# A change to a kernel

A Trainium2 kernel in raw Bass. Each change is traced through the code before it is run; then its result is given, and at the end why.

## The inputs

From the reference program:

~~~python
D_MODEL = 1024
BATCH = 1
SEQ = 256
DEPTH = 1
DEC_BATCH = 8
DEC_SEQ = 1
PAST_LEN = 2048
PAGE_SIZE = 128
D_MIX = D_MODEL
DA = D_MIX // 2
H_A = 8
BH = DA // H_A
DB = D_MIX - DA
H_B = 4
DV = DB // H_B
DK = DV // 2
GATE_RANK = 16
GATE_TAU = 16.0
GLA_CHUNK = 64
CONV_W = 4
C_RG = 8.0
IN_COLS = 2 * DA + 2 * H_B * DK + 2 * DB + GATE_RANK
N_EXPERTS = 32
TOP_K = 4
D_FF = D_MODEL
SWIGLU_ALPHA = 1.702
SWIGLU_LIMIT = 7.0
MOE_BLOCK = 128
N_META = 16
EPS = 1e-6
kernel_name = 'hymba_rglru_gla_moe_step'
_drawn_inputs = setup_inputs
def setup_inputs(seed: int = 0) -> dict:
    key = jax.random.key(seed)
    ks = iter(jax.random.split(key, 40))
    nrm = lambda shape, scale: scale * jax.random.normal(next(ks), shape, jnp.float32)
    a_base = jax.random.uniform(next(ks), (DEPTH, DA), jnp.float32, 0.9, 0.999) ** (1.0 / C_RG)
    lam = jnp.log(a_base) - jnp.log1p(-a_base)
    return {
        'x_prompt': nrm((BATCH, SEQ, D_MODEL), 1.0),
        'x_sample': nrm((DEC_BATCH, DEC_SEQ, D_MODEL), 1.0),
        'state_conv': nrm((DEPTH, DEC_BATCH, CONV_W - 1, DA), 1.0),
        'state_lru': nrm((DEPTH, DEC_BATCH, DA), 0.5),
        'state_gla': nrm((DEPTH, DEC_BATCH, H_B, DK, DV), 0.5),
        'meta': nrm((N_META, D_MODEL), 1.0),
        'g_mix': 1.0 + nrm((DEPTH, D_MODEL), 0.02),
        'w_in': nrm((DEPTH, D_MODEL, IN_COLS), D_MODEL ** -0.5),
        'conv_w': nrm((DEPTH, CONV_W, DA), CONV_W ** -0.5),
        'conv_b': nrm((DEPTH, DA), 0.02),
        'w_rg_a': nrm((DEPTH, H_A, BH, BH), BH ** -0.5),
        'b_rg_a': nrm((DEPTH, DA), 0.02),
        'w_rg_x': nrm((DEPTH, H_A, BH, BH), BH ** -0.5),
        'b_rg_x': nrm((DEPTH, DA), 0.02),
        'lam': lam,
        'gn_a': 1.0 + nrm((DEPTH, DA), 0.02),
        'w_gate_up': nrm((DEPTH, GATE_RANK, H_B * DK), GATE_RANK ** -0.5),
        'b_gate': nrm((DEPTH, H_B * DK), 0.1),
        'gn_b': 1.0 + nrm((DEPTH, DV), 0.02),
        'w_out': nrm((DEPTH, D_MIX, D_MODEL), D_MIX ** -0.5),
        'g_ffn': 1.0 + nrm((DEPTH, D_MODEL), 0.02),
        'w_router': nrm((DEPTH, D_MODEL, N_EXPERTS), D_MODEL ** -0.5),
        'b_router': nrm((DEPTH, N_EXPERTS), 0.01),
        'w_gu': nrm((DEPTH, N_EXPERTS, D_MODEL, 2 * D_FF), D_MODEL ** -0.5),
        'b_gu': nrm((DEPTH, N_EXPERTS, 2 * D_FF), 0.02),
        'w_down': nrm((DEPTH, N_EXPERTS, D_FF, D_MODEL), D_FF ** -0.5),
        'b_down': nrm((DEPTH, N_EXPERTS, D_MODEL), 0.02),
        'g_final': 1.0 + nrm((D_MODEL,), 0.02),
    }
def setup_inputs(seed=0):
    import zlib
    import numpy as np
    out = dict(_drawn_inputs(seed))
    spreads = {}
    factors = {'b_rg_a': 5.676, 'b_rg_x': 4.087, 'b_gu': 6.325, 'b_down': 7.29, 'g_final': 3.073}
    for name, (base, spread) in spreads.items():
        noise = np.random.default_rng([zlib.crc32(name.encode()), seed]).standard_normal(out[name].shape)
        drawn = base * np.exp(spread * noise) if base else spread * noise
        out[name] = __import__('jax').numpy.asarray(drawn.astype(out[name].dtype))
    for name, factor in factors.items():
        out[name] = (out[name] * factor).astype(out[name].dtype)
    return out
~~~

## The kernel

This version passes the check below. Parts that the changes do not touch are left out, as marked.

~~~python
import concourse.bass as bass
from concourse import mybir
from contextlib import ExitStack
def hybrid_layer_kernel(nc, A, O):
    fp32 = mybir.dt.float32
    f32r = mybir.dt.float32r
    i32 = mybir.dt.int32
    ALU = mybir.AluOpType
    ACT = mybir.ActivationFunctionType
    AX = mybir.AxisListType
    P = 128
    NM = A["meta"].shape[0]
    SEQ, D = A["x_prompt"].shape[1:]
    NB = A["x_sample"].shape[0]
    TP = NM + SEQ
    NT = TP + NB
    DA = A["state_lru"].shape[2]
    HB, DK, DV = A["state_gla"].shape[2:]
    GR = A["w_gate_up"].shape[1]
    NE, FF = A["w_gu"].shape[1], A["w_down"].shape[2]
    EPS = 1e-6
    CH = 64
    SB = 16
    NCH = SEQ // CH
    NSB = CH // SB
    KD = D // P
    MA = DA // P
    HP = HB // 2
    TC = 3
    TL = NT - 2 * P
    NF = 2 * FF // P
    C_RG, TAU, TOPK = 8.0, 16.0, 4
    ALPHA, LIMIT = 1.702, 7.0
    CLAMP = 40.0
    S = 64
    NV = NE * -(-NT // S)
    NPIECE = 12
    NATIVE = (2, 9)
    GU = list(range(8))
    DN = list(range(8, 12))
    split_gu = [p for p in GU if p not in NATIVE]
    split_dn = [p for p in DN if p not in NATIVE]
    ring_slot = {(p, q): 2 * (n % 2) + q for n, p in enumerate(split_gu + split_dn) for q in range(2)}
    assert len(split_gu + split_dn) % 2 == 0
    TURNS = len(split_gu) % 2 == 1
    def order(p, n, ahead=True, q=1):
        ng, nd = 2 * len(split_gu), 2 * len(split_dn)
        if p in GU:
            before = 0 if isinstance(n, int) and n == 0 else n * (ng + nd) - nd
            return before + 2 * split_gu.index(p) + q + 1
        return (n + 1) * (ng + nd) - nd + (ng if ahead else 0) + 2 * split_dn.index(p) + q + 1
    BY_POOL = [(3, 0), (4, 1), (6, 0)]
    def low_order(p, n, ahead=True, q=1):
        mine = (p, q) in BY_POOL
        gu, dn = ([(a, b) for a in pieces for b in range(2) if ((a, b) in BY_POOL) == mine] for pieces in (split_gu, split_dn))
        if p in GU:
            before = 0 if isinstance(n, int) and n == 0 else n * (len(gu) + len(dn)) - len(dn)
            at = before + gu.index((p, q)) + 1
        else:
            at = (n + 1) * (len(gu) + len(dn)) - len(dn) + (len(gu) if ahead else 0) + dn.index((p, q)) + 1
        return "lo_made_pool" if mine else "lo_made", at
    ctx = ExitStack()
    with ctx:
        sems = {}
        def sem(name):
            if name not in sems:
                sems[name] = ctx.enter_context(nc.semaphore(name))
            return sems[name]
        def sb(stack, name, shape, dt=fp32):
            return stack.enter_context(nc.sbuf_tensor(name, shape, dt))
        raw = sb(ctx, "raw", [P, NPIECE, 2048])
# ... lines 72 to 75 left out
        pv = sb(ctx, "pv", [P, 47])
# ... lines 77 to 79 left out
        small = sb(ctx, "small", [P, 112])
        flag = sb(ctx, "flag", [P, 1], i32)
        G_MIX, CONV_W, CONV_B, BRA, BRX, LAM, GNA, BGATE, GNB = 0, 8, 24, 28, 32, 36, 40, 44, 46
# ... lines 83 to 85 left out
        proj = sb(mx, "proj", [P, 20, NT])
# ... lines 87 to 96 left out
        ringhi = sb(me, "ringhi", [P, 4, 1024], f32r)
# ... lines 98 to 103 left out
        GT = sb(me, "GT", [P, TC * P])
# ... lines 105 to 109 left out
        ps = ctx.enter_context(nc.psum_tensor("ps", [P, 8, 512], fp32))
        def flat(a):
            return a.rearrange("p a n -> p (a n)")
# ... lines 113 to 116 left out
            def __init__(self, ap):
                self.ap, self.at = ap, 0
            def cut(self, *dims):
                n = 1
                for d in dims:
                    n *= d
                got = self.ap[:, self.at:self.at + n]
                self.at += n
                assert self.at <= self.ap.shape[1]
                if len(dims) == 2:
                    got = got.rearrange("p (a b) -> p a b", a=dims[0])
                elif len(dims) == 3:
                    got = got.rearrange("p (a b c) -> p a b c", a=dims[0], b=dims[1])
                return got
        early = Area(flat(raw[:, 4:8, :]))
# ... lines 132 to 140 left out
        PT = early.cut(NCH + 1, HB, CH)
        XW = TP + 3
# ... lines 143 to 152 left out
        VT = second.cut(NCH + 1, HB * DV)
        KT = second.cut(NCH + 1, HB * DK)
# ... lines 155 to 159 left out
        aa, tt = spare[:, 0], spare[:, 1]
        S0 = flat(wv[:, 0])[:, 0:2048].rearrange("p (b a v) -> p b a v", b=NB, a=HP)
        Sn = flat(wv[:, 0])[:, 2048:4096].rearrange("p (b a v) -> p b a v", b=NB, a=HP)
        kflat = kI.rearrange("p a b n -> p (a b n)")
        T2 = kflat[:, 0:MA * NT].rearrange("p (m n) -> p m n", m=MA)
        NO = 3 + NB + 1 + NB
        OT = kflat[:, 1120:1120 + MA * NO].rearrange("p (m n) -> p m n", m=MA)
        OS = kflat[0:NO, 1280:1280 + DA]
        T3 = early.ap[:, 1808:1808 + MA * NT].rearrange("p (m n) -> p m n", m=MA)
        eS = small[:, 24:24 + HP * NB].rearrange("p (a b) -> p a b", a=HP)
        qS = [small[:, n:n + HP * NB].rearrange("p (a b) -> p a b", a=HP) for n in (40, 93)]
        qE = [qE, ta]
        eb = small[:, 56:56 + HP * (NCH + 1)].rearrange("p (a c) -> p a c", a=HP)
        eps = small[:, 110:111]
        ssq, rstd = small[:, 0:3], small[:, 4:7]
        nsp8, la0, la1, la2 = (small[:, 8 + 4 * n:12 + 4 * n] for n in range(4))
        WA = flat(tt)[:, 0:MA * P].rearrange("p (m n) -> p m n", m=MA)
        WX = flat(tt)[:, MA * P:2 * MA * P].rearrange("p (m n) -> p m n", m=MA)
# ... lines 178 to 192 left out
        GTd = GT[0:NE, :]
        gfin = flat(raw[:, 0:1, :])[:, 0:D]
        yout = flat(raw[:, 1:3, :])[:, 0:TC * D].rearrange("p (c d) -> p c d", c=TC)
        junk = raw[:, 4, 0:D]
        chunks = [(0, NM)] + [(NM + CH * c, CH) for c in range(NCH)]
        rows_of = [P, P, TL]
        x = A["x_prompt"]
        block = ctx.enter_context(nc.Block())
        TILES = [("in_lr", lambda k: wlr[:, k, :], None)]
        for name, w, slot in (("in_qk", wqk, 0), ("in_xa", wxa, 8), ("in_v", wv[:, 0], 4), ("in_ya", wv[:, 1], 12), ("in_g", wv[:, 2], 16)):
            for m in range(4):
                TILES.append((name, (lambda k, w=w, m=m: w[:, k, m * P:(m + 1) * P]), slot + m))
        XA_TILES, V_TILES, YA_TILES, G_TILES = (range(4 * n + 5, 4 * n + 9) for n in range(4))
        BY_DVE = 5
        def evacuator(t):
            return ("proj_dve", t + 1) if t < BY_DVE else ("proj_act", t + 1 - BY_DVE)
        def e_of(i):
            return i if isinstance(i, int) else i % NE
        def by_tile(ap):
            return ap.rearrange("a (r c) -> (a r) c", c=P)
# ... lines 213 to 218 left out
        def _(sp):
            def load(dst, src, name):
                sp.dma_start(dst, src).then_inc(sem(name), 16)
# ... lines 222 to 314 left out
            sp.wait_ge(sem("out_y"), 64)
        def passes(eng, body, load_flag=True):
            body(0)
            body(1)
            with eng.Fori(2, NE) as i:
                body(i)
            eng.wait_ge(sem("flag_ready"), 1)
            over = eng.value_load(flag[0:1, 0:1], min_val=0, max_val=1)
            with eng.If(over):
                with eng.Fori(NE, NV) as i:
                    body(i)
            last = over * (NV - NE) + NE
            body(last, ahead=False)
            body(last + 1, ahead=False, between=False)
            return last
        def lags(i, ahead, between):
            n = i if isinstance(i, int) else NE
            return ahead, between and n >= 1, n >= 2
        def ring_free(eng, p, n, ahead, q):
            turn = (p == split_gu[0] and isinstance(n, int) and n == 1) or (p == split_dn[0] and not ahead)
            at = order(p, n, ahead, q) - (2 if turn and TURNS else 4)
            if not isinstance(at, int) or at > 0:
                eng.wait_ge(sem("split_used"), at)
        def lower(eng, p, n, ahead, q):
            eng.wait_ge(sem("hi_made"), order(p, n, ahead, q))
            ring_free(eng, p, n, ahead, q)
            eng.tensor_tensor(ringlo[:, ring_slot[p, q], :], raw[:, p, q * 1024:(q + 1) * 1024],
                              ringhi[:, ring_slot[p, q], :].bitcast(fp32), ALU.subtract).then_inc(sem(low_order(p, n, ahead, q)[0]), 1)
        @block.gpsimd
        def _(pool):
# ... lines 345 to 356 left out
            pool.iota(slot_no[:, :].rearrange("p (a s) -> p a s", a=2), pattern=[[0, 2], [1, S]], base=0,
                      channel_multiplier=0, allow_small_or_imprecise_dtypes=True).then_inc(sem("slot_no_ready"), 1)
            for m in range(MA):
                for h in range(2):
# ... lines 361 to 371 left out
            def body(i, ahead=True, between=True):
                do_i, do_j, _ = lags(i, ahead, between)
                for p in GU:
                    if do_i:
                        for q in range(2):
                            if (p, q) in BY_POOL:
                                lower(pool, p, i, ahead, q)
                    if p == 3 and do_j:
                        pool.wait_ge(sem("gm_hot"), i)
                        pool.tensor_tensor(Gm[:, :, :], Gm[:, :, :], gate[:, :, bass.ds(i - 1, 1)].broadcast_to([P, TC, 2 * S]),
                                           ALU.mult).then_inc(sem("gm_ready"), 1)
                for p in DN:
                    for q in range(2):
                        if do_j and (p, q) in BY_POOL:
                            lower(pool, p, i - 1, ahead, q)
# ... lines 387 to 389 left out
        def _(act):
            chain = [0]
            def link(ins):
                chain[0] += 1
                ins.then_inc(sem("act_chain"), 1)
                act.wait_ge(sem("act_chain"), chain[0])
# ... lines 396 to 416 left out
            def take(t, function):
                act.wait_ge(sem("proj_done"), t + 1)
                act.activation(proj[:, TILES[t][2], :], ps[:, t % 4, 0:NT], function).then_inc(sem("proj_act"), 1)
            for t in (*XA_TILES, *V_TILES):
                take(t, ACT.Copy)
            for c, (t0, n) in enumerate(chunks):
                act.wait_ge(sem("turned"), c + 1)
                act.activation(VT[0:n, c, :], ps[0:n, 4 + 2 * (c % 2), :], ACT.Copy).then_inc(sem("vt"), 1)
                act.activation(KT[0:n, c, :], ps[0:n, 5 + 2 * (c % 2), 0:HB * DK], ACT.Copy).then_inc(sem("vt"), 1)
            act.wait_ge(sem("vs_turned"), 1)
            act.activation(vs[0:NB, :], ps[0:NB, 6, :], ACT.Copy).then_inc(sem("vs_ready"), 1)
            for t in YA_TILES:
                take(t, ACT.Gelu_apprx_tanh)
            for m in range(MA):
                act.wait_ge(sem("rg_done"), 2 * m + 1)
                act.activation(rr[:, m, :], ps[:, 6, 0:NT], ACT.Sigmoid, bias=pv[:, BRA + m:BRA + m + 1]).then_inc(sem("rg_sig"), 1)
                act.wait_ge(sem("rg_done"), 2 * m + 2)
                act.activation(ii[:, m, :], ps[:, 7, 0:NT], ACT.Sigmoid, bias=pv[:, BRX + m:BRX + m + 1]).then_inc(sem("rg_sig"), 1)
            act.wait_ge(sem("log_a"), 1)
            act.activation(aa, rr, ACT.Exp).then_inc(sem("a_ready"), 1)
# ... lines 437 to 439 left out
            for t in G_TILES:
                take(t, ACT.Silu)
            act.activation(tt, tt, ACT.Sqrt, scale=2.0).then_inc(sem("om_root"), 1)
            act.wait_ge(sem("eps_ready"), 1)
            act.wait_ge(sem("a_sum"), 1)
            act.wait_ge(sem("b_used"), 1)
            link(act.activation(aa[:, 0, :], ps[:, 6, 0:NT], ACT.Ln, scale=1.0 / DA, bias=eps))
            act.activation(aa[:, 0, :], aa[:, 0, :], ACT.Exp, scale=-0.5).then_inc(sem("rstd_a"), 1)
            act.wait_ge(sem("o_done"), 1)
            act.wait_ge(sem("b_used"), 1)
            act.activation(tt, ps[:, 0:HB, 0:NT], ACT.Square).then_inc(sem("o_sq"), 1)
            act.wait_ge(sem("b_sum"), 1)
            link(act.activation(T3, ps[:, 4:8, 0:NT], ACT.Ln, scale=1.0 / DV, bias=eps))
            act.activation(T3, T3, ACT.Exp, scale=-0.5).then_inc(sem("rstd_b"), 1)
            def turn_u2(c):
                for n in (2 * c, 2 * c + 1):
                    act.wait_ge(sem("u2_turned"), n + 1)
                    act.activation(u2T[:, 4 * (n % 2):4 * (n % 2) + 4, c * P:(c + 1) * P],
                                   ps[:, n, :].rearrange("p (k t) -> p k t", k=4), ACT.Copy).then_inc(sem("u2T_ready"), 1)
            for c in range(TC):
                act.wait_ge(sem("h_ready"), 2 * c + 2)
                if c == 0:
                    act.wait_ge(sem("out_mix"), 16 * (1 + NB + 5))
                act.activation(u2[:, c, :], yacc[:, c, :], ACT.Square, accum_out=ssq[:, c:c + 1]).then_inc(sem("ssq"), 1)
                act.wait_ge(sem("var"), c + 2)
                act.activation(rstd[:, c:c + 1], ssq[:, c:c + 1], ACT.Sqrt).then_inc(sem("std"), 1)
                if c >= 1:
                    turn_u2(c - 1)
            for c in range(TC):
                act.wait_ge(sem("u2_ready"), c + 1)
                act.activation(uhi[:, c, :], u2[:, c, :], ACT.Copy).then_inc(sem("uhi_ready"), 1)
            turn_u2(TC - 1)
            act.wait_ge(sem("lg_shift"), 1)
            act.activation(em, em, ACT.Exp).then_inc(sem("lg_exp"), 1)
            act.wait_ge(sem("gd_turned"), 1)
            act.activation(GTd, ps[0:NE, 0, 0:TC * P], ACT.Copy).then_inc(sem("gd_ready"), 1)
            def gathered_rows(n):
                act.wait_ge(sem("gathered"), n + 1)
                act.activation(yS[:, :].rearrange("p (a n) -> p a n", a=2), ps[:, 6:8, :], ACT.Copy).then_inc(sem("xr_ready"), 1)
            def turned_rows(n):
                act.wait_ge(sem("x_turned"), n + 1)
                if not isinstance(n, int) or n >= 1:
                    act.wait_ge(sem("split_used"), order(7, n - 1))
                act.activation(xT[:, :, :], ps[:, 6:8, :].rearrange("p a (k s) -> p (a k) s", k=4), ACT.Copy).then_inc(sem("xT_ready"), 1)
            gathered_rows(0)
            turned_rows(0)
            def body(i, ahead=True, between=True):
                do_i, do_j, do_m = lags(i, ahead, between)
                static = isinstance(i, int)
                def hi(p, n):
                    if p in NATIVE:
                        return
                    act.wait_ge(sem(f"piece_in{p}"), 16 * n + 16)
                    for q in range(2):
                        ring_free(act, p, n, ahead, q)
                        act.activation(ringhi[:, ring_slot[p, q], :], raw[:, p, q * 1024:(q + 1) * 1024], ACT.Copy).then_inc(sem("hi_made"), 1)
                def low_rows(n):
                    if n == 0:
                        act.wait_ge(sem("split_used"), order(7, i))
                        if not static or i >= 1:
                            act.wait_ge(sem("guS_ready"), 2 * i)
                    else:
                        act.wait_ge(sem("guS_ready"), 2 * i + 1)
                    act.activation(xr[0:S, :].rearrange("p (a n) -> p a n", a=2), ps[S:2 * S, 2 * n:2 * n + 2, :], ACT.Copy).then_inc(sem("low_ready"), 1)
                if do_i:
                    hi(0, i)
                if do_m:
                    act.wait_ge(sem("split_used"), order(11, i - 2, do_j))
                    if not static or i >= 3:
                        act.wait_ge(sem("scattered"), 6 * (i - 2))
                    if do_i:
                        act.wait_ge(sem("x_turned"), i + 1)
                    act.activation(yS[:, :].rearrange("p (a n) -> p a n", a=2), ps[:, 4:6, :], ACT.Copy).then_inc(sem("yS_ready"), 1)
                if do_i:
                    hi(1, i)
                if do_m:
                    act.wait_ge(sem("gt_turned"), i - 1)
                    act.activation(GT[:, :], ps[:, 6 if do_i else 0, 0:TC * P], ACT.Copy).then_inc(sem("gt_ready"), 1)
                if do_i:
                    hi(2, i)
                    hi(3, i)
                if do_j:
                    act.wait_ge(sem("clipped"), i)
                    act.activation(sig[:, :], hS[:, 0, :], ACT.Sigmoid, scale=ALPHA).then_inc(sem("sig_ready"), 1)
                if do_i:
                    hi(4, i)
                if do_j:
                    act.wait_ge(sem("acted"), i)
                    if not static or i >= 2:
                        act.wait_ge(sem("split_used"), order(11, i - 2))
                    act.activation(actT[:, :, 0:S], sig[:, :].rearrange("p (k s) -> p k s", k=KD), ACT.Copy).then_inc(sem("act_hi"), 1)
                if do_i:
                    for p in (5, 6, 7):
                        hi(p, i)
                if do_j:
                    hi(8, i - 1)
                if do_i:
                    gathered_rows(i + 1)
                    low_rows(0)
                if do_j:
                    hi(9, i - 1)
                    hi(10, i - 1)
                if do_i:
                    turned_rows(i + 1)
                    low_rows(1)
                if do_j:
                    hi(11, i - 1)
            last = passes(act, body)
            act.wait_ge(sem("added"), 6 * last + 6)
            for c in range(TC):
                act.activation(junk, yacc[:, c, :], ACT.Square, accum_out=ssq[:, c:c + 1]).then_inc(sem("ssq"), 1)
                act.wait_ge(sem("ssq"), 2 * TC + c + 1)
            act.wait_ge(sem("var"), 2 + TC)
            act.activation(rstd, ssq, ACT.Sqrt).then_inc(sem("std"), 1)
        @block.vector
        def _(dve):
            chain = [0]
            def link(*many):
                for ins in many:
                    chain[0] += 1
                    ins.then_inc(sem("dve_chain"), 1)
                dve.wait_ge(sem("dve_chain"), chain[0])
# ... lines 562 to 567 left out
            dve.wait_ge(sem("par_turned"), 1)
            dve.tensor_copy(pv[:, :], ps[:, 0, 0:47]).then_inc(sem("par_ready"), 1)
            dve.tensor_copy(cs, ps[:, 1, 0:MA * 32].rearrange("p (m n) -> p m n", m=MA)).then_inc(sem("par_ready"), 1)
            dve.tensor_copy(bguT[:, :, :], ps[:, 2, :].rearrange("p (f e) -> p f e", f=NF)).then_inc(sem("par_ready"), 1)
# ... lines 572 to 578 left out
            for k in range(KD):
                dve.wait_ge(sem("u_turned"), k + 1)
                dve.tensor_scalar(uT[:, k, :], ps[:, k, 0:NT], pv[:, G_MIX + k:G_MIX + k + 1], None, ALU.mult).then_inc(sem("uT_ready"), 1)
            lam = pv[:, LAM:LAM + MA]
            dve.scalar_tensor_tensor(out=la0, in0=lam, scalar=-1.0, in1=lam, op0=ALU.mult, op1=ALU.max).then_inc(sem("lam_abs"), 1)
# ... lines 584 to 596 left out
            def take(t):
                dve.wait_ge(sem("proj_done"), t + 1)
                if t == 0:
                    dve.tensor_copy(lrT[:, :], ps[0:GR, 0, 0:NT]).then_inc(sem("proj_dve"), 1)
                else:
                    dve.tensor_copy(proj[:, TILES[t][2], :], ps[:, t % 4, 0:NT]).then_inc(sem("proj_dve"), 1)
# ... lines 603 to 684 left out
            dve.wait_ge(sem("v_used"), 1)
            dve.tensor_tensor(Sn, Sn, S0, ALU.add).then_inc(sem("sample_state"), 1)
            dve.wait_ge(sem("rg_sig"), 2 * MA)
            for m in range(MA):
# ... lines 689 to 719 left out
            dve.wait_ge(sem("proj_done"), len(TILES))
            dve.wait_ge(sem("rstd_a"), 1)
            for m in range(MA):
                dve.scalar_tensor_tensor(out=uT[:, m, :], in0=xc[:, m, :], scalar=pv[:, GNA + m:GNA + m + 1], in1=aa[:, 0, :],
                                         op0=ALU.mult, op1=ALU.mult).then_inc(sem("mix_ready"), 1)
            dve.wait_ge(sem("o_done"), 1)
            dve.wait_ge(sem("o_sq"), 1)
            dve.wait_ge(sem("proj_act"), 16)
            link(dve.scalar_tensor_tensor(out=proj[:, 16:20, :], in0=ps[:, 0:4, 0:NT], scalar=pv[:, GNB:GNB + 1], in1=proj[:, 16:20, :],
                                          op0=ALU.mult, op1=ALU.mult))
            dve.wait_ge(sem("rstd_b"), 1)
            dve.tensor_tensor(uT[:, 4:8, :], proj[:, 16:20, :], T3, ALU.mult).then_inc(sem("mix_ready"), 1)
            for c in range(TC):
                r = rows_of[c]
                for n in range(2):
                    dve.wait_ge(sem("out_done"), 2 * c + n + 1)
                    dst = yacc[0:r, c, n * 512:(n + 1) * 512]
# ... lines 737 to 745 left out
            dve.wait_ge(sem("slot_no_ready"), 1)
            dve.tensor_scalar(selz[:, :, 0:S], slot_no[:, 0:S].unsqueeze(1).broadcast_to([P, TC, S]), 0.0, None, ALU.mult).then_inc(sem("selz_edges"), 1)
            dve.tensor_scalar(selz[:, :, 2 * S:3 * S], slot_no[:, 0:S].unsqueeze(1).broadcast_to([P, TC, S]), 0.0, None, ALU.mult).then_inc(sem("selz_edges"), 1)
            for c in range(TC):
                dve.wait_ge(sem("uhi_ready"), c + 1)
                dve.tensor_tensor(ulo[:, c, :], u2[:, c, :], uhi[:, c, :].bitcast(fp32), ALU.subtract).then_inc(sem("ulo_ready"), 1)
            dve.wait_ge(sem("lg_done"), 1)
            link(dve.tensor_copy(lg, ps[:, 6, 0:TC * NE].rearrange("p (c e) -> p c e", c=TC)))
            top = gtv.rearrange("p c e -> p (c e)")[:, 0:TC * 8].rearrange("p (c n) -> p c n", c=TC)
            top = small[:, 66:66 + TC * 8].rearrange("p (c n) -> p c n", c=TC)
            link(*[dve.max(top[:, c, :], lg[:, c, :]) for c in range(TC)])
            v4 = top[:, :, TOPK - 1:TOPK].broadcast_to([P, TC, NE])
            link(dve.tensor_tensor(gtv, lg, v4, ALU.is_gt), dve.tensor_tensor(eq, lg, v4, ALU.is_equal))
# ... lines 759 to 786 left out
            def one_hot(n):
                if not isinstance(n, int) or n >= 1:
                    dve.wait_ge(sem("gathered"), n)
                dve.tensor_tensor(selz[:, :, S:2 * S], slot_no[:, 0:S].unsqueeze(1).broadcast_to([P, TC, S]),
                                  pos[:, :, bass.ds(n, 1)].broadcast_to([P, TC, S]), ALU.is_equal).then_inc(sem("sel_ready"), 1)
            one_hot(0)
            one_hot(1)
            def body(i, ahead=True, between=True):
                do_i, do_j, do_m = lags(i, ahead, between)
                def lo(p, n, halves=(0, 1)):
                    if p in NATIVE:
                        return
                    for q in halves:
                        if (p, q) not in BY_POOL:
                            lower(dve, p, n, ahead, q)
                i_is_first = isinstance(i, int) and i == 0
                def add_biases(us):
                    for u in us:
                        c, n = divmod(u, 2)
                        dve.wait_ge(sem("bd_done"), u + 1)
                        dst = yacc[:, c, n * 512:(n + 1) * 512]
                        dve.tensor_tensor(dst, ps[:, 4 + n, :], dst, ALU.add).then_inc(sem("added"), 1)
                def collect(us):
                    for u in us:
                        c, n = divmod(u, 2)
                        dve.wait_ge(sem("scattered"), 6 * (i - 2) + u + 1)
                        if u == 0:
                            dve.wait_ge(sem("added"), 6 * (i - 2) + 6)
                        dst = yacc[:, c, n * 512:(n + 1) * 512]
                        dve.tensor_tensor(dst, ps[:, 6 + u % 2, :], dst, ALU.add).then_inc(sem("added"), 1)
                if do_i:
                    lo(0, i)
                    lo(1, i)
                if do_j:
                    dve.wait_ge(sem("gu_turned"), i)
                    for n in range(2):
                        dve.tensor_tensor(hS[:, n, :].rearrange("p (k s) -> p k s", k=8), ps[:, 6 + n, :].rearrange("p (k s) -> p k s", k=8),
                                          bguT[:, 8 * n:8 * n + 8, bass.ds(e_of(i - 1), 1)].broadcast_to([P, 8, S]), ALU.add).then_inc(sem("biased"), 1)
                    dve.wait_ge(sem("biased"), 2 * i)
                    dve.tensor_scalar(hS[:, 0, :], hS[:, 0, :], LIMIT, None, ALU.min).then_inc(sem("clipped"), 1)
# ... lines 827 to 833 left out
                    dve.tensor_tensor(Gm[:, :, :], slot_no[:, :].unsqueeze(1).broadcast_to([P, TC, 2 * S]),
                                      pos[:, :, bass.ds(i - 1, 1)].broadcast_to([P, TC, 2 * S]), ALU.is_equal).then_inc(sem("gm_hot"), 1)
                    dve.wait_ge(sem("lin_clipped"), i)
                    dve.scalar_tensor_tensor(out=hS[:, 1, :], in0=hS[:, 1, :], scalar=1.0, in1=hS[:, 0, :], op0=ALU.add, op1=ALU.mult).then_inc(sem("product"), 1)
                if do_i:
                    lo(3, i, (1,))
                if do_m:
                    collect((0, 1))
                if i_is_first:
                    add_biases((0, 1))
                if do_j:
                    dve.wait_ge(sem("product"), i)
                    dve.wait_ge(sem("sig_ready"), i)
                    dve.tensor_tensor(sig[:, :], hS[:, 1, :], sig[:, :], ALU.mult).then_inc(sem("acted"), 1)
                if do_i:
                    lo(4, i)
                if do_m:
                    collect((2, 3))
                if i_is_first:
                    add_biases((2, 3))
                if do_i:
                    lo(5, i)
                if do_m:
                    collect((4, 5))
                if i_is_first:
                    add_biases((4, 5))
                if do_j:
                    dve.wait_ge(sem("act_hi"), i)
                    dve.tensor_tensor(actT[:, :, S:2 * S], sig[:, :].rearrange("p (k s) -> p k s", k=KD),
                                      actT[:, :, 0:S].bitcast(fp32), ALU.subtract).then_inc(sem("act_lo"), 1)
                if do_i:
                    lo(6, i)
                    lo(7, i)
                if do_j:
                    lo(8, i - 1)
                if do_i:
                    one_hot(i + 2)
                for n in range(2):
                    if do_i:
                        dve.wait_ge(sem("low_ready"), 2 * i + n + 1)
                        if n == 0 and (not isinstance(i, int) or i >= 1):
                            dve.wait_ge(sem("gu_turned"), i)
                        dve.tensor_tensor(guS[:, n * 1024:(n + 1) * 1024].rearrange("p (a n) -> p a n", a=2), ps[0:S, 2 * n:2 * n + 2, :],
                                          xr[0:S, :].rearrange("p (a n) -> p a n", a=2), ALU.add).then_inc(sem("guS_ready"), 1)
                    if do_j:
                        if n == 0:
                            lo(9, i - 1)
                        lo(10 + n, i - 1)
            passes(dve, body)
            dve.wait_ge(sem("ssq"), 3 * TC)
            dve.tensor_scalar(ssq, ssq, 1.0 / D, EPS, ALU.mult, ALU.add).then_inc(sem("var"), 1)
            dve.wait_ge(sem("std"), 2 + TC)
            link(dve.reciprocal(rstd, rstd))
            dve.wait_ge(sem("gfin_in"), 16)
            for c in range(TC):
# ... lines 889 to 891 left out
        def _(pe):
# ... lines 893 to 909 left out
            def project(t):
                name, w, _ = TILES[t]
                rows = GR if t == 0 else P
                pe.wait_ge(sem(name), 16)
                if t >= 4:
                    who, n = evacuator(t - 4)
                    pe.wait_ge(sem(who), n)
                for k in range(KD):
                    last = pe.matmul(ps[0:rows, t % 4, 0:NT], w(k), uT[:, k, :], start=(k == 0), stop=(k == KD - 1))
                last.then_inc(sem("proj_done"), 1)
# ... lines 920 to 967 left out
            for m in range(MA):
                for g, wt in enumerate((WA, WX)):
                    if m:
                        pe.wait_ge(sem("rg_sig"), 2 * (m - 1) + g + 1)
                    pe.matmul(ps[:, 6 + g, 0:NT], wt[:, m, :], xc[:, m, :], start=True, stop=True).then_inc(sem("rg_done"), 1)
            for t in G_TILES:
                project(t)
# ... lines 975 to 988 left out
                        if h == 0:
                            pe.wait_ge(sem("gla_state"), c)
                        last = pe.matmul(ps[:, h, t0:t0 + n], Sg[(c - 1) % 2][:, a, :], qE[h % 2][:, a, t0:t0 + n], start=False, stop=True)
                last.then_inc(sem("o_chunk"), 1)
            pe.wait_ge(sem("gla_state"), NCH + 1)
            pe.wait_ge(sem("sample_state"), 1)
            for b in range(NB):
                for h in range(HB):
                    a, o = h // 2, 64 * (h % 2)
                    last = pe.matmul(ps[:, h, TP + b:TP + b + 1], Sn[:, b, a, :], qS[h % 2][:, a, b:b + 1], start=True, stop=True)
            last.then_inc(sem("o_done"), 1)
            pe.wait_ge(sem("ot_ready"), 1)
            for m in range(MA):
                last = pe.transpose(ps[0:NO, 5, m * P:(m + 1) * P], OT[:, m, :], ident[:, :])
            last.then_inc(sem("rows_turned"), 1)
            pe.wait_ge(sem("rg_sig"), 2 * MA)
            pe.wait_ge(sem("a_sq"), 1)
            for m in range(MA):
                last = pe.matmul(ps[:, 6, 0:NT], ones[:, :], T2[:, m, :], start=(m == 0), stop=(m == MA - 1))
            last.then_inc(sem("a_sum"), 1)
            pe.wait_ge(sem("o_sq"), 1)
            pe.wait_ge(sem("rows_ready"), 1)
            pe.wait_ge(sem("rstd_a"), 1)
            for h in range(HB):
                last = pe.matmul(ps[:, 4 + h, 0:NT], ones[:, :], tt[:, h, :], start=True, stop=True)
            last.then_inc(sem("b_sum"), 1)
            pe.wait_ge(sem("wout_in"), 16)
            pe.wait_ge(sem("mix_ready"), MA + 1)
            def project_out(c):
                r = rows_of[c]
                for n in range(2):
                    for k in range(KD):
                        last = pe.matmul(ps[0:r, 2 * c + n, :], uT[:, k, c * P:c * P + r], wout[:, k, n * 512:(n + 1) * 512], start=(k == 0), stop=(k == KD - 1))
                    last.then_inc(sem("out_done"), 1)
            def turn_u2(c):
                pe.wait_ge(sem("u2_ready"), c + 1)
                for q in range(2):
                    for k in range(4):
                        last = pe.transpose(ps[:, 2 * c + q, k * P:(k + 1) * P], u2[:, c, (4 * q + k) * P:(4 * q + k + 1) * P], ident[:, :])
                    last.then_inc(sem("u2_turned"), 1)
            def logits(c):
                pe.wait_ge(sem("u2T_ready"), 2 * c + 2)
                for k in range(KD):
                    pe.matmul(ps[:, 6, c * NE:(c + 1) * NE], u2T[:, k, c * P:(c + 1) * P], wr[:, k, :], start=(k == 0), stop=False)
                return pe.matmul(ps[:, 6, c * NE:(c + 1) * NE], ones[0:1, :], brow[0:1, :], start=False, stop=True)
# ... lines 1034 to 1057 left out
            def gather(n):
                pe.wait_ge(sem("sel_ready"), n + 1)
                for w in range(2):
                    cols = slice(w * 512, (w + 1) * 512)
                    for c in range(TC):
                        pe.matmul(ps[:, 6 + w, :], selz[:, c, S:3 * S], uhi[:, c, cols], start=(c == 0), stop=False)
                        last = pe.matmul(ps[:, 6 + w, :], selz[:, c, 0:2 * S], ulo[:, c, cols], start=False, stop=(c == TC - 1))
                last.then_inc(sem("gathered"), 1)
            def turn_rows(n):
                pe.wait_ge(sem("xr_ready"), n + 1)
                for k in range(KD):
                    last = pe.transpose(ps[:, 6 + k // 4, (k % 4) * P:(k % 4 + 1) * P], yS[:, k * P:(k + 1) * P], ident[:, :])
                last.then_inc(sem("x_turned"), 1)
# ... lines 1071 to 1073 left out
            def body(i, ahead=True, between=True):
                do_i, do_j, do_m = lags(i, ahead, between)
                def products(p, n, pairs):
                    for q in range(2):
                        if p in NATIVE:
                            if q == 0:
                                pe.wait_ge(sem(f"piece_in{p}"), 16 * n + 16)
                        else:
                            who, at = low_order(p, n, ahead, q)
# ... lines 1083 to 1094 left out
                def gu(p):
                    products(p, i, [[(ps[:, n, :], xT[:, p, :], (n % 2) * 512, p == 0, p == 7) for n in (2 * q, 2 * q + 1)] for q in range(2)])
                def dn(p):
                    products(p, i - 1, [[(ps[:, 4 + n, :], actT[:, 2 * (p - 8) + q, :], n * 512, p == 8 and q == 0, p == 11 and q == 1)
                                         for n in range(2)] for q in range(2)])
                first = isinstance(i, int) and i == 0
                def biases(us):
                    for u in us:
                        c, n = divmod(u, 2)
                        if u == 0:
                            pe.wait_ge(sem("bdn_in"), 16)
                        if u >= 2:
                            pe.wait_ge(sem("added"), u - 1)
                        pe.matmul(ps[:, 4 + n, :], GTd[:, c * P:(c + 1) * P], bdn[:, n * 512:(n + 1) * 512], start=True, stop=True).then_inc(sem("bd_done"), 1)
                def scatter(us):
                    for u in us:
                        c, n = divmod(u, 2)
                        if u >= 2:
                            pe.wait_ge(sem("added"), 6 * (i - 1) + u - 1)
                        else:
                            pe.wait_ge(sem("gt_ready"), i - 1)
                            pe.wait_ge(sem("yS_ready"), i - 1)
                            if do_j and not do_i:
                                pe.wait_ge(sem("biased"), 2 * i)
                        pe.matmul(ps[:, 6 + n, :], GT[:, c * P:(c + 1) * P], yS[:, n * 512:(n + 1) * 512], start=True, stop=True).then_inc(sem("scattered"), 1)
                def turn_gates():
                    pe.wait_ge(sem("gm_ready"), i - 1)
                    pe.wait_ge(sem("biased"), 2 * (i if do_i else i - 1))
                    for c in range(TC):
                        last = pe.transpose(ps[:, 6 if do_i else 0, c * P:(c + 1) * P], Gm[:, c, :], ident[:, :])
                    last.then_inc(sem("gt_turned"), 1)
# ... lines 1126 to 1137 left out
                if do_i:
                    gu(1)
                if do_m and (do_i or not do_j):
                    turn_gates()
                if do_i:
                    gu(2)
                if do_m:
                    scatter((0, 1))
                elif first:
                    biases((0, 1))
                if do_i:
                    gu(3)
                if do_m:
                    scatter((2, 3))
                elif first:
                    biases((2, 3))
                if do_i:
                    gu(4)
                if do_m:
                    scatter((4, 5))
                elif first:
                    biases((4, 5))
                if do_i:
                    gu(5)
                    gu(6)
                    if do_m:
                        pe.wait_ge(sem("added"), 6 * i)
                    elif do_j:
                        pe.wait_ge(sem("biased"), 2 * i)
# ... lines 1167 to 1170 left out
                    if do_m:
                        pe.wait_ge(sem("yS_ready"), i - 1)
                    dn(8)
                if do_i:
                    turn_rows(i + 1)
                if do_j:
                    for p in (9, 10, 11):
                        dn(p)
            passes(pe, body)
_INS = ["x_prompt", "x_sample", "state_conv", "state_lru", "state_gla", "meta", "g_mix", "w_in", "conv_w", "conv_b",
        "w_rg_a", "b_rg_a", "w_rg_x", "b_rg_x", "lam", "gn_a", "w_gate_up", "b_gate", "gn_b", "w_out", "g_ffn",
        "w_router", "b_router", "w_gu", "b_gu", "w_down", "b_down", "g_final"]
_OUTS = [("y_p", (1, 256, 1024)), ("y_s", (8, 1, 1024)), ("conv_p", (1, 1, 3, 512)), ("lru_p", (1, 1, 512)),
         ("gla_p", (1, 1, 4, 64, 128)), ("conv_s", (1, 8, 3, 512)), ("lru_s", (1, 8, 512)), ("gla_s", (1, 8, 4, 64, 128))]
def kernel(**inputs):
# ... lines 1186 to 1190 left out
    for name in _INS:
        a = np.ascontiguousarray(inputs[name])
        arrays[f"in_{name}"] = a
        ins[name] = nc.dram_tensor(f"in_{name}", a.shape, mybir.dt.from_np(a.dtype), kind="ExternalInput").ap()
    for name, shape in _OUTS:
        outs[name] = nc.dram_tensor(f"out_{name}", shape, mybir.dt.float32, kind="ExternalOutput").ap()
# ... lines 1197 to 1200 left out
~~~

## The check

Each version is built for the chip and then run in the instruction-level simulator with its race detector on. The run must end, and the outputs must be finite and agree with the reference within bounds. A version can fail by a data race, a semaphore race, a deadlock, NaN or inf, wrong values, a read of memory that it has not written, or a refusal by the build. The simulator fills memory that was never written with NaN and refuses most reads of bytes that still belong to an earlier tile. The race detector takes semaphore waits and drains, with what follows from them, as order. Queue order serves between TensorE's matmuls and transposes, except in the row-tile case below; on another engine it does not order a compute instruction's write after an earlier compute instruction's read, whatever the distance. It also counts as data races, when nothing orders them, two engines on one PSUM bank and 32-partition quadrant, reads included; two matmuls from different row tiles of one tiling mode into one bank and quadrant; and two Pool instructions in which different Q7 cores both read or both write the same 16 partitions, the cores being counted from each operand's start partition. A wait on an engine's compute instruction covers its earlier compute instructions. Most reads of SBUF or PSUM bytes last written under another tensor's name are refused, padding included.

## Change 1, to the kernel above

~~~diff
--- before.py
+++ after.py
@@ -167,7 +167,8 @@
         OS = kflat[0:NO, 1280:1280 + DA]
         T3 = early.ap[:, 1808:1808 + MA * NT].rearrange("p (m n) -> p m n", m=MA)
         eS = small[:, 24:24 + HP * NB].rearrange("p (a b) -> p a b", a=HP)
-        qS = [small[:, n:n + HP * NB].rearrange("p (a b) -> p a b", a=HP) for n in (40, 93)]
+        qS_AT = (40, 93)
+        qS = [small[:, n:n + HP * NB].rearrange("p (a b) -> p a b", a=HP) for n in qS_AT]
         qE = [qE, ta]
         eb = small[:, 56:56 + HP * (NCH + 1)].rearrange("p (a c) -> p a c", a=HP)
         eps = small[:, 110:111]
@@ -196,6 +197,7 @@
         junk = raw[:, 4, 0:D]
         chunks = [(0, NM)] + [(NM + CH * c, CH) for c in range(NCH)]
         rows_of = [P, P, TL]
+        sampled = ps[:, 7, 0:2 * HP * NB].rearrange("p (a b h) -> p a h b", a=HP, h=2)
         x = A["x_prompt"]
         block = ctx.enter_context(nc.Block())
         TILES = [("in_lr", lambda k: wlr[:, k, :], None)]
@@ -327,6 +329,9 @@
             body(last, ahead=False)
             body(last + 1, ahead=False, between=False)
             return last
+        EARLY = [(0, 0), (1, 0)]
+        def early(p, n):
+            return isinstance(n, int) and (p, n) in EARLY
         def lags(i, ahead, between):
             n = i if isinstance(i, int) else NE
             return ahead, between and n >= 1, n >= 2
@@ -447,7 +452,9 @@
             act.activation(aa[:, 0, :], aa[:, 0, :], ACT.Exp, scale=-0.5).then_inc(sem("rstd_a"), 1)
             act.wait_ge(sem("o_done"), 1)
             act.wait_ge(sem("b_used"), 1)
-            act.activation(tt, ps[:, 0:HB, 0:NT], ACT.Square).then_inc(sem("o_sq"), 1)
+            for a in range(HP):
+                act.activation(tt[:, 2 * a:2 * a + 2, TP:NT], sampled[:, a], ACT.Square).then_inc(sem("o_sq"), 1)
+            act.activation(tt[:, :, 0:TP], ps[:, 0:HB, 0:TP], ACT.Square).then_inc(sem("o_sq"), 1)
             act.wait_ge(sem("b_sum"), 1)
             link(act.activation(T3, ps[:, 4:8, 0:NT], ACT.Ln, scale=1.0 / DV, bias=eps))
             act.activation(T3, T3, ACT.Exp, scale=-0.5).then_inc(sem("rstd_b"), 1)
@@ -469,6 +476,14 @@
                 act.wait_ge(sem("u2_ready"), c + 1)
                 act.activation(uhi[:, c, :], u2[:, c, :], ACT.Copy).then_inc(sem("uhi_ready"), 1)
             turn_u2(TC - 1)
+            def high_halves(p, n, ahead=True):
+                if p not in NATIVE:
+                    act.wait_ge(sem(f"piece_in{p}"), 16 * n + 16)
+                    for q in range(2):
+                        ring_free(act, p, n, ahead, q)
+                        act.activation(ringhi[:, ring_slot[p, q], :], raw[:, p, q * 1024:(q + 1) * 1024], ACT.Copy).then_inc(sem("hi_made"), 1)
+            for p, n in EARLY:
+                high_halves(p, n)
             act.wait_ge(sem("lg_shift"), 1)
             act.activation(em, em, ACT.Exp).then_inc(sem("lg_exp"), 1)
             act.wait_ge(sem("gd_turned"), 1)
@@ -487,12 +502,8 @@
                 do_i, do_j, do_m = lags(i, ahead, between)
                 static = isinstance(i, int)
                 def hi(p, n):
-                    if p in NATIVE:
-                        return
-                    act.wait_ge(sem(f"piece_in{p}"), 16 * n + 16)
-                    for q in range(2):
-                        ring_free(act, p, n, ahead, q)
-                        act.activation(ringhi[:, ring_slot[p, q], :], raw[:, p, q * 1024:(q + 1) * 1024], ACT.Copy).then_inc(sem("hi_made"), 1)
+                    if not early(p, n):
+                        high_halves(p, n, ahead)
                 def low_rows(n):
                     if n == 0:
                         act.wait_ge(sem("split_used"), order(7, i))
@@ -515,6 +526,8 @@
                 if do_m:
                     act.wait_ge(sem("gt_turned"), i - 1)
                     act.activation(GT[:, :], ps[:, 6 if do_i else 0, 0:TC * P], ACT.Copy).then_inc(sem("gt_ready"), 1)
+                if do_j and not do_i:
+                    hi(8, i - 1)
                 if do_i:
                     hi(2, i)
                     hi(3, i)
@@ -531,7 +544,7 @@
                 if do_i:
                     for p in (5, 6, 7):
                         hi(p, i)
-                if do_j:
+                if do_i and do_j:
                     hi(8, i - 1)
                 if do_i:
                     gathered_rows(i + 1)
@@ -545,8 +558,8 @@
                 if do_j:
                     hi(11, i - 1)
             last = passes(act, body)
-            act.wait_ge(sem("added"), 6 * last + 6)
             for c in range(TC):
+                act.wait_ge(sem("added"), 6 * last + 2 * c + 2)
                 act.activation(junk, yacc[:, c, :], ACT.Square, accum_out=ssq[:, c:c + 1]).then_inc(sem("ssq"), 1)
                 act.wait_ge(sem("ssq"), 2 * TC + c + 1)
             act.wait_ge(sem("var"), 2 + TC)
@@ -723,10 +736,15 @@
                 dve.scalar_tensor_tensor(out=uT[:, m, :], in0=xc[:, m, :], scalar=pv[:, GNA + m:GNA + m + 1], in1=aa[:, 0, :],
                                          op0=ALU.mult, op1=ALU.mult).then_inc(sem("mix_ready"), 1)
             dve.wait_ge(sem("o_done"), 1)
-            dve.wait_ge(sem("o_sq"), 1)
+            dve.wait_ge(sem("o_sq"), HP)
             dve.wait_ge(sem("proj_act"), 16)
-            link(dve.scalar_tensor_tensor(out=proj[:, 16:20, :], in0=ps[:, 0:4, 0:NT], scalar=pv[:, GNB:GNB + 1], in1=proj[:, 16:20, :],
+            for a in range(HP):
+                dve.scalar_tensor_tensor(out=proj[:, 16 + 2 * a:18 + 2 * a, TP:NT], in0=sampled[:, a], scalar=pv[:, GNB:GNB + 1],
+                                         in1=proj[:, 16 + 2 * a:18 + 2 * a, TP:NT], op0=ALU.mult, op1=ALU.mult).then_inc(sem("o_sampled"), 1)
+            dve.wait_ge(sem("o_sq"), HP + 1)
+            link(dve.scalar_tensor_tensor(out=proj[:, 16:20, 0:TP], in0=ps[:, 0:4, 0:TP], scalar=pv[:, GNB:GNB + 1], in1=proj[:, 16:20, 0:TP],
                                           op0=ALU.mult, op1=ALU.mult))
+            dve.wait_ge(sem("o_sampled"), HP)
             dve.wait_ge(sem("rstd_b"), 1)
             dve.tensor_tensor(uT[:, 4:8, :], proj[:, 16:20, :], T3, ALU.mult).then_inc(sem("mix_ready"), 1)
             for c in range(TC):
@@ -749,6 +767,12 @@
             for c in range(TC):
                 dve.wait_ge(sem("uhi_ready"), c + 1)
                 dve.tensor_tensor(ulo[:, c, :], u2[:, c, :], uhi[:, c, :].bitcast(fp32), ALU.subtract).then_inc(sem("ulo_ready"), 1)
+            def low_halves(p, n, ahead=True, halves=(0, 1)):
+                for q in halves:
+                    if p not in NATIVE and (p, q) not in BY_POOL:
+                        lower(dve, p, n, ahead, q)
+            for p, n in EARLY:
+                low_halves(p, n)
             dve.wait_ge(sem("lg_done"), 1)
             link(dve.tensor_copy(lg, ps[:, 6, 0:TC * NE].rearrange("p (c e) -> p c e", c=TC)))
             top = gtv.rearrange("p c e -> p (c e)")[:, 0:TC * 8].rearrange("p (c n) -> p c n", c=TC)
@@ -794,11 +818,8 @@
             def body(i, ahead=True, between=True):
                 do_i, do_j, do_m = lags(i, ahead, between)
                 def lo(p, n, halves=(0, 1)):
-                    if p in NATIVE:
-                        return
-                    for q in halves:
-                        if (p, q) not in BY_POOL:
-                            lower(dve, p, n, ahead, q)
+                    if not early(p, n):
+                        low_halves(p, n, ahead, halves)
                 i_is_first = isinstance(i, int) and i == 0
                 def add_biases(us):
                     for u in us:
@@ -817,6 +838,8 @@
                 if do_i:
                     lo(0, i)
                     lo(1, i)
+                elif do_j:
+                    lo(8, i - 1)
                 if do_j:
                     dve.wait_ge(sem("gu_turned"), i)
                     for n in range(2):
@@ -837,7 +860,7 @@
                     dve.scalar_tensor_tensor(out=hS[:, 1, :], in0=hS[:, 1, :], scalar=1.0, in1=hS[:, 0, :], op0=ALU.add, op1=ALU.mult).then_inc(sem("product"), 1)
                 if do_i:
                     lo(3, i, (1,))
-                if do_m:
+                if do_m and (do_i or not do_j):
                     collect((0, 1))
                 if i_is_first:
                     add_biases((0, 1))
@@ -847,13 +870,13 @@
                     dve.tensor_tensor(sig[:, :], hS[:, 1, :], sig[:, :], ALU.mult).then_inc(sem("acted"), 1)
                 if do_i:
                     lo(4, i)
-                if do_m:
+                if do_m and (do_i or not do_j):
                     collect((2, 3))
                 if i_is_first:
                     add_biases((2, 3))
                 if do_i:
                     lo(5, i)
-                if do_m:
+                if do_m and (do_i or not do_j):
                     collect((4, 5))
                 if i_is_first:
                     add_biases((4, 5))
@@ -864,7 +887,7 @@
                 if do_i:
                     lo(6, i)
                     lo(7, i)
-                if do_j:
+                if do_i and do_j:
                     lo(8, i - 1)
                 if do_i:
                     one_hot(i + 2)
@@ -879,6 +902,8 @@
                         if n == 0:
                             lo(9, i - 1)
                         lo(10 + n, i - 1)
+                    if do_j and do_m and not do_i:
+                        collect(((0, 1, 2, 3), (4, 5))[n])
             passes(dve, body)
             dve.wait_ge(sem("ssq"), 3 * TC)
             dve.tensor_scalar(ssq, ssq, 1.0 / D, EPS, ALU.mult, ALU.add).then_inc(sem("var"), 1)
@@ -992,10 +1017,10 @@
                 last.then_inc(sem("o_chunk"), 1)
             pe.wait_ge(sem("gla_state"), NCH + 1)
             pe.wait_ge(sem("sample_state"), 1)
-            for b in range(NB):
-                for h in range(HB):
-                    a, o = h // 2, 64 * (h % 2)
-                    last = pe.matmul(ps[:, h, TP + b:TP + b + 1], Sn[:, b, a, :], qS[h % 2][:, a, b:b + 1], start=True, stop=True)
+            for a in range(HP):
+                for b in range(NB):
+                    pair = small[:, qS_AT[0] + a * NB + b:qS_AT[1] + a * NB + b + 1:qS_AT[1] - qS_AT[0]]
+                    last = pe.matmul(ps[:, 7, (a * NB + b) * 2:(a * NB + b) * 2 + 2], Sn[:, b, a, :], pair, start=True, stop=True)
             last.then_inc(sem("o_done"), 1)
             pe.wait_ge(sem("ot_ready"), 1)
             for m in range(MA):
@@ -1006,7 +1031,8 @@
             for m in range(MA):
                 last = pe.matmul(ps[:, 6, 0:NT], ones[:, :], T2[:, m, :], start=(m == 0), stop=(m == MA - 1))
             last.then_inc(sem("a_sum"), 1)
-            pe.wait_ge(sem("o_sq"), 1)
+            pe.wait_ge(sem("o_sq"), HP + 1)
+            pe.wait_ge(sem("o_sampled"), HP)
             pe.wait_ge(sem("rows_ready"), 1)
             pe.wait_ge(sem("rstd_a"), 1)
             for h in range(HB):
@@ -1141,19 +1167,19 @@
                     turn_gates()
                 if do_i:
                     gu(2)
-                if do_m:
+                if do_m and (do_i or not do_j):
                     scatter((0, 1))
                 elif first:
                     biases((0, 1))
                 if do_i:
                     gu(3)
-                if do_m:
+                if do_m and (do_i or not do_j):
                     scatter((2, 3))
                 elif first:
                     biases((2, 3))
                 if do_i:
                     gu(4)
-                if do_m:
+                if do_m and (do_i or not do_j):
                     scatter((4, 5))
                 elif first:
                     biases((4, 5))
@@ -1174,7 +1200,9 @@
                 if do_i:
                     turn_rows(i + 1)
                 if do_j:
-                    for p in (9, 10, 11):
+                    for p, us in ((9, (0, 1)), (10, (2, 3)), (11, (4, 5))):
+                        if do_m and not do_i:
+                            scatter(us)
                         dn(p)
             passes(pe, body)
 _INS = ["x_prompt", "x_sample", "state_conv", "state_lru", "state_gla", "meta", "g_mix", "w_in", "conv_w", "conv_b",
~~~

### Trace

1. Hunks in order.
 - `qS_AT`: names small columns 40 and 93.
 - `sampled`: a view of PSUM bank 7, columns 0:32.
 - `EARLY`, `early(p, n)`: rebinds the name of the Area `early`.
 - ACT `o_sq`: three squares instead of one.
 - ACT `high_halves`: hoists pieces 0 and 1 of trip 0.
 - ACT tail: `hi(8, i - 1)` moved ahead of the sigmoid; final squares wait for `added` per chunk.
 - DVE: gated product split, new `o_sampled`; `low_halves` hoisted; in the tail trip `lo(8)` goes first and `collect` goes into the last loop.
 - PE: sample matmuls into bank 7; new waits before `b_sum`; in the tail trip `scatter` is interleaved with `dn(9..11)`.

2. Shapes of the sample part. HP=2, NB=8. `pair` is `small[:, 40+x:93+x+1:53]` with x=a*8+b: exactly columns 40+x and 93+x, the two heads of qS. The output has columns (a*8+b)*2 and the next one, 32 in all. `sampled` reads (a b h) as p a h b, so `sampled[:, a]` is [128,2,8], matching `tt[:, 2*a:2*a+2, TP:NT]`. TP=272, NT=280. Each column has one start/stop matmul, so clearing has_written bits (not data) does no harm. Operands are SBUF into PSUM. Shapes hold.

3. Is bank 7 free when PE writes it? Its last printed reader is the ACT sigmoid `ii[:, 3]`. PE waits `gla_state` and `sample_state`, and the first covers that sigmoid: DVE waits `rg_sig` 2*MA before its `gla_state` increments. Besides, the chunk matmuls just before write banks 0..3, which held the G tiles (t=17..20 on 1,2,3,0) drained by ACT after the sigmoids. Ordering those writes after the drains, as the passing version requires, also orders PE after the earlier ACT sigmoids. The wait for those drains is in omitted lines. No fault is shown here.

4. ACT squares `sampled` (o_sq 1, 2), then banks 0..3 (o_sq 3). DVE waits `o_sq` HP=2, reads bank 7 while ACT is on banks 0..3, then waits 3 before reading those. Different banks, so no collision. `o_sampled` 2 precedes the product with T3. PE's `b_sum` overwrites bank 7 only after `o_sq` 3 and `o_sampled` 2. Closed by `pe.wait_ge(sem("o_sampled"), HP)`.

5. Rebinding `early`: `PT` and `T3` take their views before the `def`, so the printed uses are safe. `early` answers True only for integer n: (0,0) and (1,0). Trip 1 asks (0,1) and (1,1), both False; register n is False.

6. Hoisted halves. split_gu=[0,1,3,4,5,6,7]; orders for pieces 0 and 1 are 1,2,3,4, so `ring_free` gives at<=0 and no wait. Slots 0..3. hi_made reaches 4, DVE makes lo_made 1..4, in the same sequence as before. Piece 3 (orders 5, 6) then waits split_used 1, 2. Could ringhi bytes still be in use by mixing tensors? ACT has waited `out_mix` and `h_ready` 6, after project_out and the DVE mix. When the sync engine loads pieces 0 and 1 is left out; nothing printed ties it to lg_exp.

7. Tail trip i=last: do_i False, do_j and do_m True. With ng=14, nd=6 and n=last-1, base is (n+1)*20-6. hi(8) has the turn and waits order-2, that is base-1 and base; ACT has already waited order(11, i-2), which is base. hi(10) waits base-1 and base, hi(11) waits base+1 and base+2. hi_made keeps its sequence 8, 10, 11. DVE's `lo(8)` first needs only hi(8), which needs gt_turned from PE; since the old scatter needed gt_ready, that turn stands before it in omitted lines. No cycle.

8. Tail interleave. PE: dn(8), scatter(0,1), dn(9), scatter(2,3), dn(10), scatter(4,5), dn(11). DVE: lo(10), collect(0,1,2,3), lo(11), collect(4,5). scatter(2,3) needs added for u=0,1: supplied. dn(10) needs lo(10): earlier. scatter(4,5) needs added for u=2,3: supplied. dn(11) needs lo(11), after collect(0..3), before collect(4,5). No deadlock. dn uses banks 4,5 and scatter 6,7.

9. What now orders collect(4,5) of trip last against the next trip? Formerly it stood before `act_lo` and `lo(8)`, `lo(10)`, `lo(11)`; PE's wait for lo(11) covered it. Now it is the last DVE work of trip last: u=4 reads bank 6, u=5 reads bank 7.

10. Trip last+1: do_m only. PE runs `turn_gates()` then `scatter((0, 1))`, writing `ps[:, 6 + n, :]`, banks 6 and 7. Its waits, with i=last+1:
 - `gm_ready` last: Pool, behind gm_hot, issued well before the collects.
 - `biased` 2*last: early in DVE's trip last.
 - `gt_ready` last: ACT copy of bank 0, behind gt_turned.
 - `yS_ready` last: ACT, behind split_used order(11, last-1) and `scattered` 6*(last-1).

11. Does any of these pass through `added` for u=4,5? `scattered` is PE's own count; split_used for piece 11 follows lo(11), covering collect(0..3) only. ACT's waits in between (clipped, acted, hi_made's ring) all name earlier work. `added` is waited by scatter only for u>=2, and the `added` 6*i wait stands under `if do_i`. So scatter u=0 and u=1 are unordered with collect u=4 and u=5 in the same banks, all quadrants. The Trainium skill's PSUM page says two engines on one bank and quadrant must be semaphore-guarded; hardware does not arbitrate. Omitted PE lines at the top of the body are unchanged, and no such wait was needed there before.

12. Remaining places. yS in last+1 is overwritten after `scattered` 6*(last-1), all scatters of trip last: sound. GT is rewritten after gt_turned, behind those scatters: sound. Final squares: added ends at 6*last+6; chunk c is complete at 6*last+2*c+2: sound.

13. Forecast: the sample path, the hoist and the tail counts hold. Moving collect(4,5) behind lo(11) removes the only printed order between DVE's reads of banks 6 and 7 and PE's first scatters of the last trip, on every schedule. A data race is expected; the residual doubt is a wait in the omitted PE lines.

Verdict before the run: it fails with a data race (chance of passing: 14 in 100).

### Result

The version failed with a data race.

~~~text
PsumBankConflict: PSUM bank conflict (core 0): PE WRITE(ps) and the earlier DVE READ(ps) both use PSUM bank 6, partitions 0-31, and nothing orders them: the earlier instruction is DVE instruction #1330 and engine PE is only synchronized with DVE instructions through #1329.
Prior Instruction I-2201 : DVE TensorTensor wait:S[scattered]>=R[DVE_tmp_2198] out=[dt.float32@yacc_set+2048:[[3072, 128], [1, 512]]] in=[dt.float32@ps_set+3072:[[4096, 128], [1, 512]], dt.float32@yacc_set+2048:[[3072, 128], [1, 512]]] op=AluOpType.add  update:S[added]++1
Current Instruction I-3791 :  PE Matmult wait:S[yS_ready]>=R[PE_tmp_3675] out=[dt.float32@ps_set+3072:[[4096, 128], [1, 512]]] in=[dt.float32@yS_set:[[1024, 128], [1, 512]], dt.float32@GT_set:[[384, 128], [1, 128]]] start_tensor_calc=True stop_tensor_calc=True tile_size=(128, 128) tile_position=(0, 0)  update:S[scattered]++1
~~~

## Trying a fix

Steps 9 to 11 found this. Prior I-2201, DVE #1330, adds `ps_set+3072` (bank 6) into `yacc_set+2048`: collect u=4. PE's I-3791 writes bank 6 behind `yS_ready`: scatter u=0 of trip last+1, synchronized only through #1329. It needs `added` at 6*(i-1), which also covers u=5's bank 7.

~~~diff
--- before.py
+++ after.py
@@ -1141,4 +1141,6 @@
                             pe.wait_ge(sem("gt_ready"), i - 1)
                             pe.wait_ge(sem("yS_ready"), i - 1)
+                            if u == 0 and not do_j:
+                                pe.wait_ge(sem("added"), 6 * (i - 1))
                             if do_j and not do_i:
                                 pe.wait_ge(sem("biased"), 2 * i)
~~~

Six bias additions and six collects per trip from 2 to last make `added` 6*last, which is 6*(i-1) in trip last+1. Those collects need only trip last's scatters, already queued, so no deadlock. The next increment needs the new scatter u=0, so no semaphore race arises. PE queue order carries the wait to u=1. The remaining risk is a fault in the final trip or the earlier squares that the first error hid. Chance of passing: 90 in 100.

The patched version passed the check.

The run confirms that the new wait orders bank 6; u=5's bank 7 never had a message of its own. The patched version was not run on a chip. The patch cures the fault and keeps the interleave, but scatter u=0 needs only 6*(i-1)-1, so its overlap with collect u=5 is given up. The forecast's "need only trip last's scatters" is too narrow: collect u=4 also follows `lo(11, i - 1)` in DVE's program.

## Why change 1 failed

The deciding rule is in the message and on the Trainium skill's PSUM page: two engines on one bank and quadrant need a semaphore between them, reads included. Before the change, each collect of trip `last` stood ahead of low halves that PE waits for, and that wait covered it. A chip is exposed too: the page reports a collision error and wrong data, and an early matmul would overwrite unread sums.

The trace in hindsight. Steps 9 to 11 decided it and hold: they name the reads, the write, the banks and the lost order. The recounts also hold: base = 20*last-6, ring waits base-1 to base+2, and `added` at 6*last after trip `last`. The first result settles the doubt left in steps 11 and 13: no wait in the omitted PE lines orders the pair. Steps 3, 6 and 7 rested partly on left-out lines (what frees bank 7, when pieces 0 and 1 load, where `turn_gates` runs in the tail trip). The patched version passes with those places as they were, which settles them for the checker.

To carry over. When PSUM reads are moved behind the last instruction that another engine waits for, look at that engine's next access to the same bank and quadrant, here in the following trip, and check that some wait, directly or through a chain, orders it after the moved reads.
